# A change to a kernel

A Trainium2 kernel in Tile. Each change is traced through the code before it is run; then its result is given, and at the end why.

## The inputs

From the reference program:

~~~python
D_MODEL = 2048
BATCH = 1
SEQ = 512
DEPTH = 1
GRID_W = 64
ROPE_THETA = 10000.0
Q_BLOCK = 128
HEAD_DIM = 128
GQA_Q_HEADS = 8
GQA_KV_HEADS = 2
MLA_HEADS = 8
MLA_Q_RANK = 512
MLA_KV_RANK = 512
MLA_NOPE_DIM = 128
MLA_ROPE_DIM = 64
MLA_V_DIM = 128
N_BRANCHES = 2
D_FF = ((8 * D_MODEL + 3 * 256 - 1) // (3 * 256)) * 256
DEEPNORM_ALPHA = (2.0 * DEPTH) ** 0.25
DEEPNORM_BETA = (8.0 * DEPTH) ** -0.25
LN_EPS = 1e-5
RMS_EPS = 1e-6
GQA_Q_COLS = GQA_Q_HEADS * HEAD_DIM
GQA_KV_COLS = GQA_KV_HEADS * HEAD_DIM
GATE_COLS = N_BRANCHES * D_MODEL
IN_SIZES = [GQA_Q_COLS, GQA_KV_COLS, GQA_KV_COLS, MLA_Q_RANK, MLA_KV_RANK, MLA_ROPE_DIM, GATE_COLS]
IN_SPLITS = list(np.cumsum(IN_SIZES)[:-1].tolist())
IN_COLS = sum(IN_SIZES)
kernel_name = "hybrid_gqa_mla_gated_deepnorm_encoder"
_first_inputs = setup_inputs
_narrow_inputs = setup_inputs
~~~

The reference program's inputs, by name, type and shape:

~~~text
x: float32 [1, 512, 2048]
c: float32 [1, 2048]
w_ada: float32 [1, 2048, 12288]
b_ada: float32 [1, 12288]
w_in: float32 [1, 2048, 6720]
b_gates: float32 [1, 4096]
gqa_q_gain: float32 [1, 128]
gqa_k_gain: float32 [1, 128]
mla_q_gain: float32 [1, 512]
mla_kv_gain: float32 [1, 512]
w_mla_uq: float32 [1, 512, 1536]
w_mla_ukv: float32 [1, 512, 2048]
w_branch_gqa: float32 [1, 1024, 2048]
w_branch_mla: float32 [1, 1024, 2048]
w_out: float32 [1, 2048, 2048]
ln1_g: float32 [1, 2048]
ln1_b: float32 [1, 2048]
w_ffn_gate: float32 [1, 2048, 5632]
w_ffn_up: float32 [1, 2048, 5632]
w_ffn_down: float32 [1, 5632, 2048]
ln2_g: float32 [1, 2048]
ln2_b: float32 [1, 2048]
~~~

## The kernel

This version passes the check below. Parts that the changes do not touch are left out, as marked.

~~~python
import math
from contextlib import ExitStack
import numpy as np
import concourse.bass as bass
import concourse.tile as tile
from concourse import mybir
from concourse.masks import make_identity
from concourse._compat import with_exitstack
F32 = mybir.dt.float32
F32R = mybir.dt.float32r
AF = mybir.ActivationFunctionType
ALU = mybir.AluOpType
AX = mybir.AxisListType.X
PSUM = bass.MemoryType.PSUM
DRAM = bass.MemoryType.DRAM
P = 128
S = 512
D = 2048
KT = D // P
NT = S // P
FF = 5632
LAT = 512
LT = LAT // P
HD = 128
RD = 64
ALPHA = 2.0 ** 0.25
LN_EPS = 1e-5
RMS_EPS = 1e-6
GATE0 = 2624
N_EARLY = 12
BG_TOK, BG_GATES, BG_MLA, BG_MERGE = (1, 2.5, 5, 1.5)
N_SPLIT = 2
SH_STEP = 1
FILL = (2, 1, 1)
# ... lines 35 to 37 left out
XN_DVE = (1, 1, 1, 1)
H2_DVE = 0
@with_exitstack
def block_kernel(ctx: ExitStack, tc: tile.TileContext, x, c, w_ada, b_ada, w_in, b_gates, gqa_q_gain, gqa_k_gain,
# ... lines 42 to 49 left out
    def push(name, side, bufs=1, **kw):
        cm = tc.tile_pool(name=name, bufs=bufs, side=side, **kw)
        pool = cm.__enter__()
        stacks[side].append((name, cm))
        return pool
    def pop(name, side):
        top, cm = stacks[side].pop()
        assert top == name, (top, name)
        cm.__exit__(None, None, None)
    const = push("const", "left")
    stream = push("stream", "left")
    psum = ctx.enter_context(tc.tile_pool(name="psum", bufs=1, space=PSUM))
    dram = ctx.enter_context(tc.tile_pool(name="dram", bufs=1, space=DRAM))
    def bank(tag):
        return psum.tile([P, 512], F32, tag=tag, name="ps_" + tag, bufs={"g": 2, "s": 4, "t": 2}[tag])
    def mm3(ps, a, b, start, stop):
        (ah, al), (bh, bl) = a, b
        nc.tensor.matmul(ps, lhsT=ah, rhs=bh, start=start, stop=False)
        nc.tensor.matmul(ps, lhsT=ah, rhs=bl, start=False, stop=False)
        nc.tensor.matmul(ps, lhsT=al, rhs=bh, start=False, stop=stop)
    last = {}
    def raw_tile():
        return stream.tile([P, 1024], F32, tag="raw", name="raw", bufs=4)
    def load_raw(w, r0, nk, c0, n, src=raw_tile):
        raw = src()
        v = raw[:, :nk * n].rearrange("p (k n) -> p k n", k=nk)
        last["dma"] = nc.sync.dma_start(out=v, in_=w[r0:r0 + nk * P, c0:c0 + n].rearrange("(k p) n -> p k n", p=P))
        return raw, v
    def split(src, n):
        h = stream.tile([P, 1024], F32R, tag="wh", name="wh", bufs=4)
        l = stream.tile([P, 1024], F32R, tag="wl", name="wl", bufs=4)
        nc.scalar.copy(out=h[:, :n], in_=src)
        nc.vector.tensor_tensor(out=l[:, :n], in0=src, in1=h[:, :n], op=ALU.subtract)
        return h, l
    def load_split(w, r0, nk, c0, n):
        raw, _ = load_raw(w, r0, nk, c0, n)
        h, l = split(raw[:, :nk * n], nk * n)
        return (h[:, :nk * n].rearrange("p (k n) -> p k n", k=nk), l[:, :nk * n].rearrange("p (k n) -> p k n", k=nk))
    def pair(hl, *idx):
        return hl[0][idx], hl[1][idx]
    ident = const.tile([P, P], F32, name="ident")
    make_identity(nc, ident)
    ones = const.tile([P, P], F32, name="ones")
    nc.vector.memset(ones, 1.0)
    neghalf = const.tile([P, 4], F32, name="neghalf")
    nc.gpsimd.memset(neghalf, -0.5)
    bcols = const.tile([P, P], F32, name="bcols")
    vcols = const.tile([P, 2 * LT], F32, name="vcols")
    csil = const.tile([P, KT], F32, name="csil")
    modc = const.tile([P, 4 * KT], F32, name="modc")
    SHIFT1, SCALE1, SHIFT2, SCALE2 = 0, KT, 2 * KT, 3 * KT
    gbias = const.tile([P, 32], F32, name="gbias")
    qgain = const.tile([P, HD], F32, name="qgain")
    kgain = const.tile([P, HD], F32, name="kgain")
    tab_m = const.tile([P, NT, 2, RD], F32, name="tab_m")
    yg_d = dram.tile([8, P, S], F32, name="yg_d")
    gates_d = dram.tile([32, P, S], F32, name="gates_d")
    rows_d = dram.tile([2, D], F32, name="rows_d")
    h2_d = dram.tile([4, P, 4, S], F32, name="h2_d")
    x2_d = dram.tile([NT, P, D], F32, name="x2_d")
    hid_d = dram.tile([FF // (2 * P), P, 4, 256], F32, name="hid_d")
    set1_d = dram.tile([FF // (2 * P), P, 3, 256], F32, name="set1_d")
    set2_d = dram.tile([FF // (2 * P), P, 4, 256], F32, name="set2_d")
# ... lines 113 to 116 left out
    vrow = ph0.tile([KT, P], F32, name="vrow")
    nc.sync.dma_start(out=vrow, in_=c[0].rearrange("(j p) -> j p", p=P))
    xt = []
    for t in range(NT):
        a = xp0.tile([P, D], F32, name=f"xt{t}")
# ... lines 122 to 124 left out
    brow = ph0.tile([P, P], F32, name="brow")
    nc.scalar.dma_start(out=brow[0:96, :], in_=b_ada[0].rearrange("(j p) -> j p", p=P))
    nc.scalar.dma_start(out=brow[96:128, :], in_=b_gates[0].rearrange("(j p) -> j p", p=P))
    grow = ph0.tile([2 * LT, P], F32, name="grow")
# ... lines 129 to 140 left out
    def rstd_of(pool, var, eps, n=1, scale=None):
        r = pool.tile([P, 4], F32, tag="rstd", name="rstd", bufs=8)
        if scale is None:
            nc.gpsimd.tensor_scalar(out=r[:, :n], in0=var, scalar1=eps, scalar2=None, op0=ALU.add)
        else:
            nc.gpsimd.tensor_scalar(out=r[:, :n], in0=var, scalar1=scale, scalar2=eps, op0=ALU.mult, op1=ALU.add)
        nc.gpsimd.tensor_tensor(out=r[:, :n], in0=r[:, :n], in1=neghalf[:, :n], op=ALU.pow)
        return r
    def ln_stats(pool, st):
        mv = pool.tile([P, 2], F32, tag="mv", name="mv", bufs=8)
        nc.vector.bn_aggr(out=mv, in_=st)
        return mv, rstd_of(pool, mv[:, 1:2], LN_EPS)
    small = const
    xnT_all = ph0.tile([P, KT, S], F32, name="xnT")
    xnT = [xnT_all[:, k, :] for k in range(KT)]
    for t in range(NT):
        st = small.tile([P, 4, 6], F32, tag="bn", name="bn", bufs=8)
# ... lines 158 to 167 left out
    def bg_tile():
        return bgp["pool"].tile([P, 1024], F32, tag="braw", name="braw", bufs=3)
    def matvec(units, vec, n, done, src, ahead, pat="VA"):
        pool, nb = (bgp["pool"], 1) if ahead else (ph0, 2)
        acc = pool.tile([P, 512], F32, tag="acc", name="acc", bufs=nb)
        acc2 = pool.tile([P, 512], F32, tag="acc2", name="acc2", bufs=nb)
# ... lines 174 to 177 left out
        for w, r0, nk, c0 in units:
# ... lines 179 to 182 left out
            for k in range(nk):
# ... lines 184 to 193 left out
                else:
                    dst = acc2 if first[1] else pool.tile([P, 512], F32, tag="tmp", name="tmp", bufs=2)
# ... lines 196 to 210 left out
    def acc_columns(acc, n):
        ps = bank("t")
        for m in range(n // P):
            nc.tensor.matmul(ps[:, m:m + 1], lhsT=acc[:, m * P:(m + 1) * P], rhs=ones[:, 0:1], start=True, stop=True)
        return ps
    def ada_units(mod, kt0, n):
        nk = 1024 // n
        return [(w_ada, u * nk * P, nk, mod * D + kt0 * P) for u in range(KT // nk)]
    def ada_cols(mod, kt0, n, dst, plus1, src=None, ahead=0, pat="VA"):
        def done(acc):
            m = n // P
            ps = acc_columns(acc, n)
            o = modc[:, dst + kt0:dst + kt0 + m]
            b0 = 16 * mod + kt0
            nc.vector.tensor_tensor(out=o, in0=ps[:, 0:m], in1=bcols[:, b0:b0 + m], op=ALU.add)
            if plus1:
                nc.vector.tensor_scalar(out=o, in0=o, scalar1=1.0, scalar2=None, op0=ALU.add)
        return matvec(ada_units(mod, kt0, n), csil, n, done, src or bg_tile, ahead, pat)
    def ada_row(mod, j, dst):
        def done(acc):
            ps = bank("t")
            nc.tensor.matmul(ps, lhsT=ones, rhs=acc, start=True, stop=True)
            r = bgp["pool"].tile([P, 512], F32, tag="tmp", name="row", bufs=2)[0:1, :]
            nc.scalar.dma_start(out=r, in_=b_ada[0:1, mod * D + j * 512:mod * D + (j + 1) * 512])
            nc.vector.tensor_tensor(out=r, in0=ps[0:1, :], in1=r, op=ALU.add)
            nc.scalar.dma_start(out=rows_d[dst:dst + 1, j * 512:(j + 1) * 512], in_=r)
        return matvec(ada_units(mod, 4 * j, 512), csil, 512, done, bg_tile, 1)
    def gate_bias(p):
        def done(acc):
            ps = acc_columns(acc, 256)
            nc.vector.tensor_tensor(out=gbias[:, 2 * p:2 * p + 2], in0=ps[:, 0:2], in1=gbias[:, 2 * p:2 * p + 2], op=ALU.add)
        return matvec([(w_in, u * 512, 4, GATE0 + 256 * p) for u in range(4)], modc[:, SHIFT1:SHIFT1 + KT], 256, done, bg_tile, 1)
    def run_all(g):
        for _ in g:
            pass
    hT = [(ht_pool.tile([P, S], F32R, name=f"hTh{k}"), ht_pool.tile([P, S], F32R, name=f"hTl{k}")) for k in range(KT)]
    def scale_h(k):
        sc = modc[:, SCALE1 + k:SCALE1 + k + 1]
        h, l = hT[k]
        nc.scalar.mul(h, xnT[k], sc)
        nc.vector.scalar_tensor_tensor(out=l, in0=xnT[k], scalar=sc, in1=h.bitcast(F32), op0=ALU.mult, op1=ALU.subtract)
    def shift_h(k):
        sc = modc[:, SCALE1 + k:SCALE1 + k + 1]
        sh = modc[:, SHIFT1 + k:SHIFT1 + k + 1]
        h, l = hT[k]
        nc.vector.tensor_scalar(out=xnT[k], in0=xnT[k], scalar1=sc, scalar2=sh, op0=ALU.mult, op1=ALU.add)
        nc.scalar.copy(out=h, in_=xnT[k])
        nc.vector.tensor_tensor(out=l, in0=xnT[k], in1=h, op=ALU.subtract)
    def store_gate(ct, ps):
        g = gst.tile([P, S], F32, tag="gst", name="gst", bufs=3)
        nc.scalar.copy(out=g, in_=ps)
        nc.scalar.dma_start(out=gates_d[ct], in_=g)
    def gate_load(p, q):
        return load_split(w_in, q * 512, 4, GATE0 + 256 * p, 256)
    def gate_mm(hl, q, banks, ks=range(4)):
        for i in range(2):
            for k in ks:
                kt = 4 * q + k
                mm3(banks[i], pair(hl, slice(None), k, slice(i * P, (i + 1) * P)), hT[kt], kt == 0, kt == KT - 1)
    def gate_unit(p, q, banks):
        gate_mm(gate_load(p, q), q, banks)
    turn = [0]
    def any_tile():
        turn[0] += 1
        tag = ("raw", "wh", "wl")[turn[0] % 3]
        return stream.tile([P, 1024], F32, tag=tag, name="raw", bufs=4)
    def lead_tile():
        return lead.tile([P, 1024], F32, tag="lraw", name="lraw", bufs=8)
    def six():
        return [bank("s") for _ in range(4)] + [bank("g") for _ in range(2)]
    def steps(g, n):
        for _ in range(n):
            next(g, None)
    def scale_all(q):
        for k in range(4):
            scale_h(4 * q + k)
    def shift_all(q):
        for k in range(4):
            shift_h(4 * q + k)
# ... lines 290 to 345 left out
    def bg_all():
        for j in range(4):
            yield from ada_row(2, j, 0)
        for p in range(N_EARLY // 2):
            yield from gate_bias(p)
        for j in range(4):
            yield from ada_row(5, j, 1)
        for j in range(4):
            yield from ada_cols(4, 4 * j, 512, SCALE2, True, ahead=1)
        for j in range(4):
            yield from ada_cols(3, 4 * j, 512, SHIFT2, False, ahead=1)
    bg = bg_all()
    debt = [0.0]
    def bg_step(n):
        debt[0] += n
        while debt[0] >= 1.0:
            debt[0] -= 1.0
            next(bg, None)
    gq = push("gq", "right")
    p1 = push("p1", "right")
    tab_g = p1.tile([P, NT, 2, HD], F32, name="tab_g")
    nc.scalar.dma_start(out=tab_g, in_=rope_g)
    def tok_chunk(c0, n, banks):
        step = 2 if n <= 512 else 1
        for u in range(KT // step):
            hl = load_split(w_in, u * step * P, step, c0, n)
            for t in range(NT):
                for k in range(step):
                    kt = u * step + k
                    mm3(banks[t][:, :n], pair(hT[kt], slice(None), slice(t * P, (t + 1) * P)), pair(hl, slice(None), k),
                        kt == 0, kt == KT - 1)
            yield
    def rope(v, tab, nh, hd, tmp, eng=nc.gpsimd):
        n = nh * hd
        qv = v.rearrange("p (h i e) -> p h i e", h=nh, e=2)
        tv = tmp[:, :n].rearrange("p (h i e) -> p h i e", h=nh, e=2)
        sv = tab[:, 1, :].rearrange("p (i e) -> p i e", e=2)
        cv = tab[:, 0, :].unsqueeze(1).broadcast_to([P, nh, hd])
        q3 = v.rearrange("p (h d) -> p h d", h=nh)
        for e in range(2):
            eng.tensor_tensor(out=tv[:, :, :, e], in0=qv[:, :, :, 1 - e],
                                    in1=sv[:, :, e].unsqueeze(1).broadcast_to([P, nh, hd // 2]), op=ALU.mult)
        nc.vector.tensor_tensor(out=q3, in0=q3, in1=cv, op=ALU.mult)
        nc.vector.tensor_tensor(out=v, in0=v, in1=tmp[:, :n], op=ALU.add)
    def sumsq(pool, tag, src, nh, hd):
        ss = small.tile([P, 4], F32, tag="ss", name="ss", bufs=8)
        junk = pool.tile([P, 512], F32, tag=tag, name="junk", bufs=4)
        for h in range(nh):
            nc.scalar.activation(out=junk[:, :hd], in_=src[:, h * hd:(h + 1) * hd], func=AF.Square, accum_out=ss[:, h:h + 1])
        return ss
    def head_rstd(ev, nh):
        ss = sumsq(p1, "junk", ev, nh, HD)
        return rstd_of(small, ss[:, :nh], RMS_EPS, nh, 1.0 / HD)
    def head_norm_rope(ev, nh, gain, t, r):
        for h in range(nh):
            v = ev[:, h * HD:(h + 1) * HD]
            nc.vector.scalar_tensor_tensor(out=v, in0=v, scalar=r[:, h:h + 1], in1=gain, op0=ALU.mult, op1=ALU.mult)
        tmp = p1.tile([P, 512], F32, tag="tmp", name="rtmp", bufs=3)
        rope(ev[:, :nh * HD], tab_g[:, t], nh, HD, tmp)
    def transpose4(evs, c0, ps, rows=P):
        for t in range(NT):
            nc.tensor.transpose(ps[:rows, t * P:(t + 1) * P], evs[t][:, c0:c0 + rows], ident)
    kT = [(gq.tile([P, S], F32R, name=f"kTh{i}"), gq.tile([P, S], F32R, name=f"kTl{i}")) for i in range(2)]
    vG = [(gq.tile([P, 256], F32R, name=f"vGh{t}"), gq.tile([P, 256], F32R, name=f"vGl{t}")) for t in range(NT)]
    qT = [gq.tile([P, S], F32, name=f"qT{h}") for h in range(8)]
    def evac(pool, banks, n):
        evs = []
        for t in range(NT):
            ev = pool.tile([P, 576], F32, tag="ev", name="ev", bufs=4)
            nc.scalar.copy(out=ev[:, :n], in_=banks[t][:, :n])
            evs.append(ev)
        return evs
    def chunk_then(chunk, at, pending, rate):
        for i, _ in enumerate(chunk):
            bg_step(rate)
            if i == at and pending is not None:
                pending()
# ... lines 423 to 430 left out
        def tr():
            for i in range(2):
                ps = bank("t")
                transpose4(evs, i * HD, ps)
                h, l = kT[i]
                nc.scalar.copy(out=h, in_=ps)
                nc.vector.tensor_tensor(out=l, in0=ps, in1=h, op=ALU.subtract)
        return tr
    def post_q(banks, h0):
        evs = evac(p1, banks, 512)
        rs = [head_rstd(evs[t], 4) for t in range(NT)]
        for t in range(NT):
            head_norm_rope(evs[t], 4, qgain, t, rs[t])
        def tr():
            for i in range(4):
                ps = bank("t")
                transpose4(evs, i * HD, ps)
                nc.scalar.copy(out=qT[h0 + i], in_=ps)
        return tr
# ... lines 450 to 457 left out
    pend = post_q(banks, 4)
    def gate_units(pairs):
        for p in pairs:
            b = [bank("g"), bank("g")]
            for q in range(4):
                gate_unit(p, q, b)
                yield
            for i in range(2):
                store_gate(2 * p + i, b[i])
    fill = gate_units(range(N_EARLY // 2, 15))
    def fill_step(n):
        for _ in range(n):
            if next(fill, 1) is None:
                bg_step(BG_GATES)
# ... lines 472 to 474 left out
    def softmax(pool, sps, scale):
        ps_ = []
        for t in range(NT):
            mx = small.tile([P, 1], F32, tag="mx", name="mx", bufs=8)
            nc.vector.tensor_reduce(out=mx, in_=sps[t], axis=AX, op=ALU.max, negate=True)
            nb = small.tile([P, 1], F32, tag="nb", name="nb", bufs=8)
            nc.vector.tensor_scalar(out=nb, in0=mx, scalar1=scale, scalar2=None, op0=ALU.mult)
            p = pool.tile([P, S], F32, tag="p", name="p", bufs=4)
            sm = small.tile([P, 1], F32, tag="sm", name="sm", bufs=8)
            nc.scalar.activation(out=p, in_=sps[t], func=AF.Exp, bias=nb, scale=scale, accum_out=sm)
            rs = small.tile([P, 1], F32, tag="rs", name="rs", bufs=8)
# ... lines 486 to 489 left out
    def transpose_p(pool, pt, half):
        o = []
        for jp in range(2):
# ... lines 493 to 497 left out
            h = pool.tile([P, S], F32R, tag="pth", name="pth", bufs=4)
            l = pool.tile([P, S], F32R, tag="ptl", name="ptl", bufs=4)
# ... lines 500 to 503 left out
    def pv(ptT, vs):
        ps = bank("s")
        for half in range(2):
            for j in range(NT):
                mm3(ps[:, half * 256:(half + 1) * 256], vs[j], ptT[half][j], j == 0, j == NT - 1)
        return ps
    at1 = push("at1", "right")
    gscale = HD ** -0.5
    for h in range(8):
        qh = at1.tile([P, S], F32R, tag="qh", name="qh", bufs=2)
        ql = at1.tile([P, S], F32R, tag="ql", name="ql", bufs=2)
# ... lines 515 to 528 left out
        yt = gst.tile([P, S], F32, tag="gst", name="yt", bufs=3)
# ... lines 530 to 536 left out
    qlat = [(lat.tile([P, S], F32R, name=f"qlh{k}"), lat.tile([P, S], F32R, name=f"qll{k}")) for k in range(LT)]
    kvlat = [(lat.tile([P, S], F32R, name=f"kvh{k}"), lat.tile([P, S], F32R, name=f"kvl{k}")) for k in range(LT)]
    krh = lat.tile([P, S], F32R, name="krh")
    krl = lat.tile([P, S], F32R, name="krl")
    qs = [lat.tile([P, S], F32R, name=f"qs{h}") for h in range(8)]
    def lat_norm(evs):
        for t in range(NT):
            ss = sumsq(lw, "s4", evs[t], 1, LAT)
            r = rstd_of(small, ss[:, 0:1], RMS_EPS, 1, 1.0 / LAT)
            nc.vector.tensor_scalar(out=evs[t][:, :LAT], in0=evs[t][:, :LAT], scalar1=r[:, 0:1], scalar2=None, op0=ALU.mult)
    def lat_tr(evs, dst, g0):
        for k in range(LT):
            ps = bank("t")
            transpose4(evs, k * P, ps)
            gcol = vcols[:, g0 + k:g0 + k + 1]
            h, l = dst[k]
            nc.scalar.mul(h, ps, gcol)
            nc.vector.scalar_tensor_tensor(out=l, in0=ps, scalar=gcol, in1=h.bitcast(F32), op0=ALU.mult, op1=ALU.subtract)
# ... lines 555 to 560 left out
    evk = [lw.tile([P, 576], F32, tag="ev", name="ev", bufs=4) for _ in range(NT)]
# ... lines 562 to 569 left out
    for t in range(NT):
        tmp = lw.tile([P, 512], F32, tag="tmp", name="rtmp", bufs=2)
        rope(evk[t][:, 512:576], tab_m[:, t], 1, RD, tmp)
        kr = lw.tile([P, 512], F32, tag="s4", name="kr", bufs=4)
# ... lines 574 to 581 left out
    for u in range(2):
        raw = stream.tile([P, 1024], F32, tag="raw", name="raw", bufs=4)
# ... lines 584 to 595 left out
    for t in range(NT):
        tmp = lw.tile([P, 512], F32, tag="tmp", name="rtmp", bufs=2)
# ... lines 598 to 609 left out
    def slots(pool, c):
        big = [[pool.tile([P, 4, 512], F32R, tag=f"{c}{x}{g}", name=f"{c}{x}{g}") for x in "hl"] for g in range(2)]
        return big, [(big[i // 4][0][:, i % 4, :], big[i // 4][1][:, i % 4, :]) for i in range(8)]
# ... lines 613 to 615 left out
    def mtile(tag):
        return (mh.tile([P, S], F32R, tag=tag + "h", name=tag + "h", bufs=2),
                mh.tile([P, S], F32R, tag=tag + "l", name=tag + "l", bufs=2))
    def evac_hl(dst, ps):
        nc.scalar.copy(out=dst[0], in_=ps)
        nc.vector.tensor_tensor(out=dst[1], in0=ps, in1=dst[0], op=ALU.subtract)
    class Proj:
        pass
    def proj_qk(o, w):
        uq, uk = w
        ps = bank("g")
        for k in range(LT):
            mm3(ps, pair(uq, slice(None), k), qlat[k], k == 0, k == LT - 1)
        o.q = mtile("qn")
        evac_hl(o.q, ps)
        ps = bank("g")
        for k in range(LT):
            mm3(ps, pair(uk, slice(None), k), kvlat[k], k == 0, k == LT - 1)
        o.k = mtile("kn")
        evac_hl(o.k, ps)
    def qk_w(h):
        return load_split(w_mla_uq, 0, 4, h * 192, 128), load_split(w_mla_ukv, 0, 4, h * 256, 128)
    def v_w(i):
        raw = raw_tile()
        v = raw.rearrange("p (k h d) -> p k h d", k=4, h=2)
        for e in range(2):
            c0 = (2 * i + e) * 256 + P
            nc.sync.dma_start(out=v[:, :, e, :], in_=w_mla_ukv[:, c0:c0 + P].rearrange("(k p) d -> p k d", p=P))
        h, l = split(raw, 1024)
        return h.rearrange("p (k n) -> p k n", k=4), l.rearrange("p (k n) -> p k n", k=4)
    def proj_v(vs, w, t, ps):
        for k in range(LT):
            mm3(ps[:, (t % 2) * 256:(t % 2 + 1) * 256], pair(kvlat[k], slice(None), slice(t * P, (t + 1) * P)),
                pair(w, slice(None), k), k == 0, k == LT - 1)
        if t % 2 == 1:
            a = (mh.tile([P, S], F32R, tag="vmh", name="vmh", bufs=4), mh.tile([P, S], F32R, tag="vml", name="vml", bufs=4))
            evac_hl(a, ps)
            vs.append(a)
# ... lines 654 to 661 left out
    for half in range(2):
        hs = range(4 * half, 4 * half + 4)
        st4 = []
        for t in range(NT):
            s4 = lw.tile([P, 512], F32, tag="s4", name="s4", bufs=4)
# ... lines 667 to 718 left out
    for h in range(8):
        a = (yp.tile([P, S], F32R, name=f"yGh{h}"), yp.tile([P, S], F32R, name=f"yGl{h}"))
        yt = mw.tile([P, S], F32, tag="yt", name="yt", bufs=2)
# ... lines 722 to 725 left out
    for p in range(8):
# ... lines 727 to 737 left out
        for i in range(2):
            ct = 2 * p + i
            gt = []
            for br in range(2):
                g = mw.tile([P, S], F32, tag="gl", name="gl", bufs=4)
# ... lines 743 to 760 left out
    x2 = [xp.tile([P, D], F32, name=f"x2_{t}") for t in range(NT)]
    wo = push("wo", "right")
    gate1 = wo.tile([P, D], F32, name="gate1")
    g1 = wo.tile([P, D], F32, name="g1")
    b1 = wo.tile([P, D], F32, name="b1")
    big_a, h2 = slots(a_pool, "A")
    h2g = list(big_a)
    def neg_mean_rstd(mv, r):
        nb = small.tile([P, 1], F32, tag="nmr", name="nmr", bufs=8)
        nc.vector.tensor_scalar(out=nb, in0=mv[:, 0:1], scalar1=r[:, 0:1], scalar2=-1.0, op0=ALU.mult, op1=ALU.mult)
        return nb
    def affine(v, j, mv, r, nb, g, b, dve):
        if dve:
            nc.vector.scalar_tensor_tensor(out=v, in0=v, scalar=mv[:, 0:1], in1=g, op0=ALU.subtract, op1=ALU.mult)
            nc.vector.scalar_tensor_tensor(out=v, in0=v, scalar=r[:, 0:1], in1=b, op0=ALU.mult, op1=ALU.add)
        else:
            nc.scalar.activation(out=v, in_=v, func=AF.Identity, scale=r[:, 0:1], bias=nb)
            nc.vector.tensor_tensor(out=v, in0=v, in1=g, op=ALU.mult)
            nc.gpsimd.tensor_tensor(out=v, in0=v, in1=b, op=ALU.add)
    def ln1(t, st):
        mv, r = ln_stats(small, st)
        nb = neg_mean_rstd(mv, r)
        st2 = small.tile([P, 4, 6], F32, tag="bn", name="bn", bufs=8)
        for j in range(4):
            cs = slice(j * 512, (j + 1) * 512)
            v = x2[t][:, cs]
            affine(v, j, mv, r, nb, g1[:, cs], b1[:, cs], LN1_DVE[j])
            nc.vector.bn_stats(out=st2[:, j, :], in_=v)
        mv2, r2 = ln_stats(small, st2)
        nb2 = neg_mean_rstd(mv2, r2)
        xn = []
        for j in range(4):
            a = wo.tile([P, 512], F32, tag="xn", name="xn", bufs=4)
# ... lines 794 to 796 left out
            else:
                nc.scalar.activation(out=a, in_=v, func=AF.Identity, scale=r2[:, 0:1], bias=nb2)
            xn.append(a)
        return xn
    def h2_from(xn, t):
        if len(h2g) == 2:
            big_m, hm = slots(m0, "M")
            h2g.extend(big_m)
            h2.extend(hm)
        sl = slice(t * P, (t + 1) * P)
        for k4 in range(4):
# ... lines 808 to 810 left out
            tmp = wo.tile([P, 512], F32, tag="tmp", name="mt", bufs=2)
# ... lines 812 to 823 left out
    def out_half(half, hooks):
        sts = [small.tile([P, 4, 6], F32, tag="bn", name="bn", bufs=8) for _ in range(2)]
        for cc in range(4):
            cs = slice(cc * 512, (cc + 1) * 512)
            bb = [bank("s") for _ in range(2)]
            for u in range(8):
                hl = load_split(w_out, u * 256, 2, cc * 512, 512)
                if half == 0 and u in (2, 4, 6):
                    dst, src = {2: (gate1, rows_d[0]), 4: (g1, ln1_g[0]), 6: (b1, ln1_b[0])}[u]
                    with tc.issue_after(last["dma"].ins):
                        nc.sync.dma_start(out=dst[:, cs], in_=src[cs].partition_broadcast(P))
                if u in (3, 5):
                    t = 2 * half + (u - 3) // 2
                    with tc.issue_after(last["dma"].ins):
                        nc.sync.dma_start(out=x2[t][:, cs], in_=x2d[t * P:(t + 1) * P, cs])
                for i in range(2):
                    for k in range(2):
# ... lines 841 to 843 left out
                        mm3(bb[i], (mh_[:, sl], ml_[:, sl]), pair(hl, slice(None), k), kt == 0, kt == KT - 1)
                if (cc, u) in hooks:
                    hooks[cc, u]()
            for i in range(2):
                t = 2 * half + i
                tmp = wo.tile([P, 512], F32, tag="tmp", name="otmp", bufs=2)
                nc.vector.tensor_tensor(out=tmp, in0=bb[i], in1=gate1[:, cs], op=ALU.mult)
                nc.vector.scalar_tensor_tensor(out=x2[t][:, cs], in0=x2[t][:, cs], scalar=ALPHA, in1=tmp, op0=ALU.mult, op1=ALU.add)
                nc.vector.bn_stats(out=sts[i][:, cc, :], in_=x2[t][:, cs])
        return sts
    sts0 = out_half(0, {})
    xns = {}
    def start_ln(t, sts):
        xns[t] = ln1(t, sts[t % 2])
    start_ln(0, sts0)
    hooks = {(1, 3): lambda: (h2_from(xns[0], 0), start_ln(1, sts0)), (3, 3): lambda: h2_from(xns[1], 1)}
    sts1 = out_half(1, hooks)
    pop("m1", "left")
    sw = push("sw", "left")
    def etile():
        return sw.tile([P, 4, 256], F32, tag="eg", name="eg", bufs=2)
    SLOT = ((3, 1), (0, 2))
    def gu_units(f0, banks, cols, pcols=slice(None)):
        for w, bb in ((w_ffn_gate, banks[0:2]), (w_ffn_up, banks[2:4])):
            for q in range(4):
                hl = load_split(w, q * 512, 4, f0 * P, 256)
                for i in range(2):
                    for k in range(4):
                        kt = 4 * q + k
                        mm3(bb[i][:, pcols], pair(hl, slice(None), k, slice(i * P, (i + 1) * P)), pair(h2[kt], slice(None), cols),
                            kt == 0, kt == KT - 1)
    lead_hid = [etile() for _ in range(N_SPLIT)]
    def gu_half(g, half):
        cols = slice(half * 256, (half + 1) * 256)
        bb = [bank("s") for _ in range(2)]
        gu_units(2 * g, [bb[0][:, 0:256], bb[1][:, 0:256], bb[0][:, 256:512], bb[1][:, 256:512]], cols, slice(0, 256))
        for i in range(2):
            sg = lead_hid[g][:, SLOT[i][half], :]
            nc.scalar.activation(out=sg, in_=bb[i][:, 0:256], func=AF.Silu)
            nc.vector.tensor_tensor(out=sg, in0=sg, in1=bb[i][:, 256:512], op=ALU.mult)
    def store_hid(g, e):
        nc.scalar.dma_start(out=hid_d[g], in_=e)
    start_ln(2, sts1)
# ... lines 887 to 891 left out
    for t in range(NT):
        nc.scalar.dma_start(out=x2_d[t], in_=x2[t])
    pop("wo", "right")
    pop("xp", "right")
    sop = push("sop", "right")
    sh = sop.tile([P, KT // 2, 4, 256], F32R, name="sh")
    sl_ = sop.tile([P, KT // 2, 4, 256], F32R, name="sl")
    def token_sums(j):
        v = sw.tile([P, 2, 2, 256], F32, tag="tt", name="hv", bufs=2)
        nc.sync.dma_start(out=v.rearrange("p e h n -> p e (h n)"), in_=h2_d[j // 2][:, 2 * (j % 2):2 * (j % 2) + 2, :])
        ss = sw.tile([P, 4, 256], F32, tag="eu", name="ss", bufs=1)
        nc.gpsimd.tensor_tensor(out=ss[:, 0], in0=v[:, 0, 1], in1=v[:, 1, 1], op=ALU.add)
        nc.gpsimd.tensor_tensor(out=ss[:, 2], in0=v[:, 0, 1], in1=v[:, 0, 0], op=ALU.subtract)
        nc.vector.tensor_tensor(out=ss[:, 1], in0=ss[:, 0], in1=v[:, 0, 0], op=ALU.subtract)
        nc.vector.tensor_tensor(out=ss[:, 3], in0=v[:, 1, 0], in1=ss[:, 1], op=ALU.subtract)
        nc.scalar.copy(out=sh[:, j], in_=ss)
        nc.vector.tensor_tensor(out=sl_[:, j], in0=ss, in1=sh[:, j], op=ALU.subtract)
    for j in range(KT // 2):
        token_sums(j)
    for g in range(N_SPLIT):
        gu_half(g, 1)
        store_hid(g, lead_hid[g])
    def weight_sums(w, f0, u):
        raw, _ = load_raw(w, u * 512, 4, f0 * P, 256)
        b = raw.rearrange("p (j b n) -> p j b n", j=2, b=4)
        hr = sw.tile([P, 2, 3, P], F32R, tag="hr", name="hr", bufs=2)
        lr = sw.tile([P, 2, 3, P], F32R, tag="lr", name="lr", bufs=2)
        nc.scalar.copy(out=hr, in_=b[:, :, 1:4, :])
        nc.vector.tensor_tensor(out=lr, in0=b[:, :, 1:4, :], in1=hr, op=ALU.subtract)
        t = sw.tile([P, 2, 4, P], F32, tag="tt", name="tt", bufs=2)
        nc.gpsimd.tensor_tensor(out=t[:, :, 0:2, :], in0=b[:, :, 0:1, :].broadcast_to([P, 2, 2, P]), in1=b[:, :, 1:3, :], op=ALU.subtract)
        nc.gpsimd.tensor_tensor(out=t[:, :, 2, :], in0=b[:, :, 2, :], in1=t[:, :, 0, :], op=ALU.subtract)
        nc.gpsimd.tensor_tensor(out=t[:, :, 3, :], in0=b[:, :, 3, :], in1=t[:, :, 2, :], op=ALU.subtract)
        h, l = split(t.rearrange("p j b n -> p (j b n)"), 1024)
        return hr, lr, h.rearrange("p (j b n) -> p j b n", j=2, b=4), l.rearrange("p (j b n) -> p j b n", j=2, b=4)
    PRODUCTS = ((3, 0, True, 0, (0, 0), None), (0, 0, True, 2, (1, 0), None), (2, 1, True, 1, None, 3), (1, 1, True, -1, None, 0),
                (1, 0, False, -2, None, 2), (0, 1, False, -3, None, 1), (2, 0, False, -4, (1, 1), None))
    def strassen(w, f0, tags, hook=None):
        bk = [bank(tag) for tag in tags]
        for u in range(4):
            hr, lr, ht, lt = weight_sums(w, f0, u)
            if hook is not None and u > 0:
                hook(u - 1)
            for c, half, first, b0, tok, si in PRODUCTS:
                for i in range(2):
# ... lines 937 to 941 left out
                    else:
                        ap = (sh[:, j, si, :], sl_[:, j, si, :])
                    mm3(bk[c][:, half * 256:(half + 1) * 256], wp, ap, j == 0 and first, j == KT // 2 - 1 and (c == 3 or not first))
        return [x.rearrange("p (h n) -> p h n", h=2) for x in bk]
    def combine(e, bk):
        nc.scalar.copy(out=e[:, 2], in_=bk[3][:, 0])
        nc.vector.tensor_tensor(out=e[:, 0:2], in0=bk[0], in1=e[:, 2:3].broadcast_to([P, 2, 256]), op=ALU.add)
        nc.vector.tensor_tensor(out=e[:, 2:4], in0=bk[1], in1=e[:, 1:2].broadcast_to([P, 2, 256]), op=ALU.add)
        nc.vector.tensor_tensor(out=e[:, 1], in0=bk[1][:, 1], in1=e[:, 2], op=ALU.add)
        nc.vector.tensor_tensor(out=e[:, 2:4], in0=bk[2], in1=e[:, 2:4], op=ALU.add)
    N_PAIR = FF // (2 * P)
    GROUPS = [[2, 3, 4, 5, 6, 7, 8, 9, 10, 11, 12, 13]]
    PLAIN = [[0, 1, 14, 15], [16, 17, 18, 19]]
    N_LAST = 2
    by_sums = [g for grp in GROUPS for g in grp]
    RING = [(a_pool, "Ah0"), (a_pool, "Al0"), (a_pool, "Ah1"), (a_pool, "Al1"),
            (m0, "Mh0"), (m0, "Ml0"), (m0, "Mh1"), (m0, "Ml1")]
    place = [0, 0]
    def ring_tile(dt=F32R):
        pool, tag = RING[place[0] % len(RING)]
        place[0] += 1
        return pool.tile([P, 4, 512], dt, tag=tag, name=tag)
    extra_tiles = []
    def half_tile():
        place[1] += 1
        if extra_tiles and place[1] % 2:
            return extra_tiles[0].tile([P, 1024], F32, tag="tp", name="tp", bufs=4)
        return raw_tile()
    def load_set(arr, g, n):
        v = half_tile()[:, :n * 256].rearrange("p (b n) -> p b n", b=n)
        nc.sync.dma_start(out=v, in_=arr[g])
        tl = ring_tile()
        nc.scalar.copy(out=tl[:, 0:n, 0:256], in_=v)
        nc.vector.tensor_tensor(out=tl[:, 0:n, 256:512], in0=v, in1=tl[:, 0:n, 0:256], op=ALU.subtract)
        return tl
    def block(tl, b, i):
        return tl[:, b, i * P:(i + 1) * P], tl[:, b, 256 + i * P:256 + (i + 1) * P]
    set1, set2, plain_hid = {}, {}, {}
    def need1(g):
        set1[g] = load_set(set1_d, g, 3)
    def need2(g):
        set2[g] = load_set(set2_d, g, 4)
    def hidden_sums(g, eg, e):
        nc.gpsimd.tensor_tensor(out=e[:, 0], in0=eg[:, 1], in1=eg[:, 2], op=ALU.add)
        nc.gpsimd.tensor_tensor(out=e[:, 1], in0=e[:, 0], in1=eg[:, 3], op=ALU.subtract)
        nc.gpsimd.tensor_tensor(out=e[:, 2], in0=eg[:, 1], in1=eg[:, 3], op=ALU.subtract)
        nc.gpsimd.tensor_tensor(out=e[:, 3], in0=eg[:, 0], in1=e[:, 1], op=ALU.subtract)
        nc.scalar.dma_start(out=set1_d[g][:, 0:2, :], in_=e[:, 0:2])
        nc.scalar.dma_start(out=set1_d[g][:, 2, :], in_=eg[:, 3])
        for b, (t, k) in enumerate(((eg, 0), (e, 2), (eg, 2), (e, 3))):
            nc.scalar.dma_start(out=set2_d[g][:, b, :], in_=t[:, k])
    first = GROUPS[0]
    def early(u):
        need1(first[u])
    for g in range(N_SPLIT, N_PAIR):
# ... lines 997 to 1001 left out
        eu = sw.tile([P, 4, 256], F32, tag="eu", name="eu", bufs=1)
        combine(eu, bk)
        nc.vector.tensor_tensor(out=eg, in0=eg, in1=eu, op=ALU.mult)
        if g in by_sums:
            hidden_sums(g, eg, eu)
        else:
            store_hid(g, eg)
    pop("sw", "left")
    dr = push("dr", "left")
    RING += [(dr, f"D{i}") for i in range(4)]
    pop("sop", "right")
    xp = push("xp", "right")
    x2 = [xp.tile([P, D], F32, name=f"x3_{t}") for t in range(NT)]
    fw = push("fw", "right")
    gate2 = fw.tile([P, D], F32, name="gate2")
    extra_tiles.append(fw)
    turn8 = [0]
    def dbank():
        turn8[0] += 1
        return bank("ssssggtt"[(turn8[0] - 1) % 8])
    def quad(v, c):
        return v.rearrange("p (h q n) -> p h q n", h=2, q=2)[:, :, c, :]
    def w_rows(g, parity, c):
        r0 = g * 256 + parity * P
        return quad(w_ffn_down[r0:r0 + P, :], c)
    def weights1(g, c):
        a, b = half_tile(), half_tile()
        av, bv = a.rearrange("p (b n) -> p b n", b=2), b[:, :512]
        nc.sync.dma_start(out=av, in_=w_rows(g, 0, c))
        nc.sync.dma_start(out=bv, in_=w_rows(g, 1, c)[:, 1, :])
        nc.gpsimd.tensor_tensor(out=av[:, 1], in0=av[:, 1], in1=av[:, 0], op=ALU.subtract)
        nc.gpsimd.tensor_tensor(out=bv, in0=bv, in1=av[:, 1], op=ALU.subtract)
        ah, al = split(a, 1024)
        bh, bl = split(bv, 512)
        return ((2, (ah[:, :512], al[:, :512])), (1, (bh[:, :512], bl[:, :512])), (0, (ah[:, 512:], al[:, 512:])))
    def weights2(g, c):
        a, b = half_tile(), half_tile()
        av, bv = a.rearrange("p (b n) -> p b n", b=2), b.rearrange("p (b n) -> p b n", b=2)
        for j in range(2):
            nc.sync.dma_start(out=av[:, j], in_=w_rows(g, 1, c)[:, 1 - j, :])
            nc.sync.dma_start(out=bv[:, j], in_=w_rows(g, 0, c)[:, 1 - j, :])
        nc.gpsimd.tensor_tensor(out=bv, in0=bv, in1=av, op=ALU.subtract)
        nc.vector.tensor_tensor(out=bv[:, 1], in0=bv[:, 0], in1=bv[:, 1], op=ALU.subtract)
        ah, al = split(a, 1024)
        bh, bl = split(b, 1024)
        return ((3, (ah[:, :512], al[:, :512])), (0, (ah[:, 512:], al[:, 512:])), (1, (bh[:, :512], bl[:, :512])),
                (2, (bh[:, 512:], bl[:, 512:])))
    later = []
    LAG = 3
    def tick(fn):
        later.append(fn)
        if len(later) > LAG:
            f = later.pop(0)
            if f is not None:
                f()
    def products(pairs, sets, weights, c, step):
        bk = None
        for u, g in enumerate(pairs):
            ws = weights(g, c)
            if bk is None:
                bk = [dbank() for _ in range(2 * len(ws))]
            step(u, False)
            for j, (b, w) in enumerate(ws):
                for i in range(2):
                    mm3(bk[2 * j + i], block(sets[g], b, i), w, u == 0, u == len(pairs) - 1)
            step(u, True)
        return bk
    def tmp_tile():
        return fw.tile([P, 512], F32, tag="tmp", name="dtmp", bufs=3)
    def add(eng, v, ps):
        eng.tensor_tensor(out=v, in0=ps, in1=v, op=ALU.add)
    def convert(c, ts=range(NT)):
        for t in ts:
            zv = quad(x2[t], c)
            xc = half_tile().rearrange("p (b n) -> p b n", b=2)
            nc.scalar.dma_start(out=xc, in_=quad(x2_d[t], c))
            nc.gpsimd.tensor_tensor(out=zv, in0=zv, in1=quad(gate2, c), op=ALU.mult)
            nc.vector.scalar_tensor_tensor(out=zv, in0=xc, scalar=ALPHA, in1=zv, op0=ALU.mult, op1=ALU.add)
    def strassen_down(gi, following):
        pairs = GROUPS[gi]
        n = len(pairs)
        def z(half, ch, i, c):
            return x2[2 * half + i][:, ch * 1024 + c * 512:ch * 1024 + (c + 1) * 512]
        following = list(following)
        for c in range(2):
            def step(u, done):
                if gi == 0 and c == 0:
                    if not done and u + 3 < n:
                        need1(pairs[u + 3])
                    if done and u == 4:
                        for cc in range(4):
                            cs = slice(cc * 512, (cc + 1) * 512)
                            nc.scalar.dma_start(out=gate2[:, cs], in_=rows_d[1][cs].partition_broadcast(P))
                if done:
                    tick((lambda g=pairs[u]: need2(g)) if c == 1 else None)
            bk = products(pairs, set1, weights1, c, step)
            if gi == 0:
                for i in range(2):
                    nc.scalar.copy(out=z(0, 0, i, c), in_=bk[i])
                for i in range(2):
                    nc.vector.tensor_tensor(out=z(1, 0, i, c), in0=bk[2 + i], in1=z(0, 0, i, c), op=ALU.add)
                for i in range(2):
                    nc.vector.tensor_tensor(out=z(0, 1, i, c), in0=bk[4 + i], in1=z(1, 0, i, c), op=ALU.add)
                    nc.scalar.copy(out=z(1, 1, i, c), in_=z(0, 1, i, c))
            else:
                for i in range(2):
                    p1 = tmp_tile()
                    nc.scalar.copy(out=p1, in_=bk[i])
                    add(nc.gpsimd, z(0, 0, i, c), p1)
                    nc.vector.tensor_tensor(out=p1, in0=bk[2 + i], in1=p1, op=ALU.add)
                    add(nc.gpsimd, z(1, 0, i, c), p1)
                    nc.vector.tensor_tensor(out=p1, in0=bk[4 + i], in1=p1, op=ALU.add)
                    add(nc.gpsimd, z(0, 1, i, c), p1)
                    add(nc.gpsimd, z(1, 1, i, c), p1)
        final = gi == len(GROUPS) - 1
        for c in range(2):
            def step(u, done):
                if done:
                    tick(following.pop(0) if following and c == 1 else None)
                if done and c == 1 and final and u % 2 and u // 2 < NT:
                    convert(0, [u // 2])
            bk = products(pairs, set2, weights2, c, step)
            for i in range(2):
                add(nc.vector, z(0, 1, i, c), bk[i])
            for i in range(2):
                add(nc.vector, z(0, 0, i, c), bk[2 + i])
            for i in range(2):
                add(nc.vector, z(1, 0, i, c), bk[4 + i])
                add(nc.vector, z(1, 1, i, c), bk[4 + i])
            for i in range(2):
                add(nc.vector, z(1, 0, i, c), bk[6 + i])
        return following
    class Hid:
        def __init__(self, h, l):
            self.h, self.l = h, l
        def at(self, i, t):
            s = slice((t % 2) * P, (t % 2 + 1) * P)
            return self.h[:, SLOT[i][t // 2], s], self.l[:, SLOT[i][t // 2], s]
    def load_hid(g):
        e = half_tile().rearrange("p (c n) -> p c n", c=4)
        nc.sync.dma_start(out=e, in_=hid_d[g])
        tl = ring_tile()
        h, l = [tl[:, 2 * x:2 * x + 2, :].rearrange("p a (b n) -> p (a b) n", b=2) for x in range(2)]
        nc.scalar.copy(out=h, in_=e)
        nc.vector.tensor_tensor(out=l, in0=e, in1=h, op=ALU.subtract)
        plain_hid[g] = Hid(h, l)
    def down(pairs, cols, following):
        following = list(following)
        for n, cc in enumerate(cols):
            cs = slice(cc * 512, (cc + 1) * 512)
            bb = [dbank() for _ in range(NT)]
            for u, g in enumerate(pairs):
                hl = load_split(w_ffn_down, g * 256, 2, cc * 512, 512)
                for t in range(NT):
                    for k in range(2):
                        mm3(bb[t], plain_hid[g].at(k, t), pair(hl, slice(None), k), u == 0 and k == 0, u == len(pairs) - 1 and k == 1)
                tick(following.pop(0) if following and n == 3 else None)
            for t in range(NT):
                tmp = tmp_tile()
                nc.vector.tensor_tensor(out=tmp, in0=bb[t], in1=gate2[:, cs], op=ALU.mult)
# ... lines 1162 to 1165 left out
    def load_last(cc, u):
        def fn():
            raw, v = load_raw(w_ffn_down, (gl + u) * 256, 2, cc * 512, 512, half_tile)
            tl = ring_tile()
            nc.gpsimd.tensor_tensor(out=v, in0=v, in1=gate2[:, cc * 512:(cc + 1) * 512].unsqueeze(1).broadcast_to([P, 2, 512]), op=ALU.mult)
            nc.scalar.copy(out=tl[:, 0:2, :], in_=v)
            nc.vector.tensor_tensor(out=tl[:, 2:4, :], in0=v, in1=tl[:, 0:2, :], op=ALU.subtract)
            for k in range(2):
                wl[cc, 2 * u + k] = (tl[:, k, :], tl[:, 2 + k, :])
        return fn
    g2, b2 = [], []
    def load_affine(dst, src):
        def fn():
            tl = ring_tile(F32)
            for j in range(4):
                dst.append(tl[:, j, :])
                nc.scalar.dma_start(out=tl[:, j, :], in_=src[0, j * 512:(j + 1) * 512].partition_broadcast(P))
        return fn
    queue = [lambda g=g: load_hid(g) for grp in PLAIN + [[gl, gl + 1]] for g in grp]
    queue += [load_last(cc, u) for cc in range(4) for u in range(N_LAST)]
    queue += [load_affine(g2, ln2_g), load_affine(b2, ln2_b)]
    for gi in range(len(GROUPS)):
        if gi + 1 < len(GROUPS):
            left = strassen_down(gi, [lambda g=g: need1(g) for g in GROUPS[gi + 1]])
            assert not left
        else:
            spare = len(RING) - len(GROUPS[gi])
            for f in queue[:spare]:
                tick(f)
            queue = strassen_down(gi, queue[spare:])
    if PLAIN:
        convert(1)
        for grp in PLAIN:
            queue = down(grp, (0, 2, 1, 3), queue)
    while later:
        f = later.pop(0)
        if f is not None:
            f()
    for f in queue:
        f()
    if not PLAIN:
        convert(1)
    for t in range(NT):
        st = small.tile([P, 4, 6], F32, tag="bn", name="bn", bufs=8)
        for cc in range(4):
            ps = dbank()
            for k in range(4):
                mm3(ps, plain_hid[gl + k // 2].at(k % 2, t), wl[cc, k], k == 0, k == 3)
            v = x2[t][:, cc * 512:(cc + 1) * 512]
            nc.vector.tensor_tensor(out=v, in0=ps, in1=v, op=ALU.add)
            nc.vector.bn_stats(out=st[:, cc, :], in_=v)
        mv, r = ln_stats(small, st)
        nb = neg_mean_rstd(mv, r)
        for j in range(4):
            cs = slice(j * 512, (j + 1) * 512)
            v = x2[t][:, cs]
            affine(v, j, mv, r, nb, g2[j], b2[j], t == NT - 1 and j != 3)
            nc.sync.dma_start(out=out2d[t * P:(t + 1) * P, cs], in_=v)
    for side in ("left", "right"):
        while stacks[side]:
            pop(stacks[side][-1][0], side)
_INS = ["x", "c", "w_ada", "b_ada", "w_in", "b_gates", "gqa_q_gain", "gqa_k_gain", "mla_q_gain", "mla_kv_gain",
        "w_mla_uq", "w_mla_ukv", "w_branch_gqa", "w_branch_mla", "w_out", "ln1_g", "ln1_b",
        "w_ffn_gate", "w_ffn_up", "w_ffn_down", "ln2_g", "ln2_b"]
def _rope_tables(dim):
    quarter = dim // 4
    inv = np.float32(10000.0) ** (-np.arange(quarter, dtype=np.float32) / np.float32(quarter))
    tok = np.arange(S)
    ang = np.concatenate([(tok // 64).astype(np.float32)[:, None] * inv, (tok % 64).astype(np.float32)[:, None] * inv], axis=1)
    cos, sin = np.cos(ang).astype(np.float32), np.sin(ang).astype(np.float32)
    tab = np.stack([np.repeat(cos, 2, axis=1), np.stack([-sin, sin], axis=-1).reshape(S, dim)])
    return tab.reshape(2, NT, P, dim).transpose(2, 1, 0, 3)
def kernel(**inputs):
# ... lines 1239 to 1243 left out
    for name, a in given:
        a = np.ascontiguousarray(a)
        arrays[f"in_{name}_dram"] = a
        args.append(nc.dram_tensor(f"in_{name}_dram", a.shape, mybir.dt.from_np(a.dtype), kind="ExternalInput").ap())
    args.append(nc.dram_tensor("out_0_dram", (1, S, D), F32, kind="ExternalOutput").ap())
# ... lines 1249 to 1253 left out
~~~

## The check

Each version is built for the chip and then run in the instruction-level simulator with its race detector on. The run must end, and the outputs must be finite and agree with the reference within bounds. A version can fail by a data race, a semaphore race, a deadlock, NaN or inf, wrong values, a read of memory that it has not written, or a refusal by the build. The simulator fills memory that was never written with NaN and refuses most reads of bytes that still belong to an earlier tile. Tile gives a tile its slot at its first write; tiles of one tag take their slots in the order in which the code first writes them, while other ready work may be reordered; a deadlock over slots is found when the kernel is built.

## Change 1, to the kernel above

~~~diff
--- before.py
+++ after.py
@@ -910,7 +910,6 @@
         token_sums(j)
     for g in range(N_SPLIT):
         gu_half(g, 1)
-        store_hid(g, lead_hid[g])
     def weight_sums(w, f0, u):
         raw, _ = load_raw(w, u * 512, 4, f0 * P, 256)
         b = raw.rearrange("p (j b n) -> p j b n", j=2, b=4)
@@ -950,8 +949,8 @@
         nc.vector.tensor_tensor(out=e[:, 1], in0=bk[1][:, 1], in1=e[:, 2], op=ALU.add)
         nc.vector.tensor_tensor(out=e[:, 2:4], in0=bk[2], in1=e[:, 2:4], op=ALU.add)
     N_PAIR = FF // (2 * P)
-    GROUPS = [[2, 3, 4, 5, 6, 7, 8, 9, 10, 11, 12, 13]]
-    PLAIN = [[0, 1, 14, 15], [16, 17, 18, 19]]
+    GROUPS = [[2, 3, 4, 5, 6, 7, 8, 9, 10, 11, 12, 13], [0, 1, 14, 15, 16, 17, 18, 19]]
+    PLAIN = []
     N_LAST = 2
     by_sums = [g for grp in GROUPS for g in grp]
     RING = [(a_pool, "Ah0"), (a_pool, "Al0"), (a_pool, "Ah1"), (a_pool, "Al1"),
@@ -990,6 +989,8 @@
         nc.scalar.dma_start(out=set1_d[g][:, 2, :], in_=eg[:, 3])
         for b, (t, k) in enumerate(((eg, 0), (e, 2), (eg, 2), (e, 3))):
             nc.scalar.dma_start(out=set2_d[g][:, b, :], in_=t[:, k])
+    for g in range(N_SPLIT):
+        hidden_sums(g, lead_hid[g], sw.tile([P, 4, 256], F32, tag="eu", name="eu", bufs=1))
     first = GROUPS[0]
     def early(u):
         need1(first[u])
@@ -1074,7 +1075,7 @@
         for t in ts:
             zv = quad(x2[t], c)
             xc = half_tile().rearrange("p (b n) -> p b n", b=2)
-            nc.scalar.dma_start(out=xc, in_=quad(x2_d[t], c))
+            nc.sync.dma_start(out=xc, in_=quad(x2_d[t], c))
             nc.gpsimd.tensor_tensor(out=zv, in0=zv, in1=quad(gate2, c), op=ALU.mult)
             nc.vector.scalar_tensor_tensor(out=zv, in0=xc, scalar=ALPHA, in1=zv, op0=ALU.mult, op1=ALU.add)
     def strassen_down(gi, following):
@@ -1179,7 +1180,7 @@
             tl = ring_tile(F32)
             for j in range(4):
                 dst.append(tl[:, j, :])
-                nc.scalar.dma_start(out=tl[:, j, :], in_=src[0, j * 512:(j + 1) * 512].partition_broadcast(P))
+                nc.sync.dma_start(out=tl[:, j, :], in_=src[0, j * 512:(j + 1) * 512].partition_broadcast(P))
         return fn
     queue = [lambda g=g: load_hid(g) for grp in PLAIN + [[gl, gl + 1]] for g in grp]
     queue += [load_last(cc, u) for cc in range(4) for u in range(N_LAST)]
~~~

### Trace

1. The hunks, in order.
 - `store_hid(g, lead_hid[g])` is removed for g = 0, 1, so `hid_d[0..1]` is no longer written.
 - `GROUPS` gains `[0, 1, 14, ..., 19]` (8 pairs) and `PLAIN` becomes empty. This touches `by_sums`, the set1/set2 loads, `RING` positions and the `queue`.
 - `hidden_sums` is called for g = 0, 1 with a new `eu` tile (bufs=1), writing `set1_d` and `set2_d`.
 - The `xc` load in `convert` moves from scalar to sync.
 - The loads in `load_affine` move from scalar to sync.

2. Do any readers of `hid_d[0]` or `hid_d[1]` remain? `load_hid` is queued for `PLAIN + [[gl, gl + 1]]`, now only gl and gl+1. The definition of `gl` is left out; `N_LAST = 2` and the 22 pairs with 0..19 already grouped leave 20 and 21. These are not in `by_sums`, so the g loop stores them with `store_hid`. The removed store has no reader.

3. Are the sums of pairs 0 and 1 written before use? `gu_half(g, 0)` presumably lies in the left-out stretch; `gu_half(g, 1)` is printed and fills `SLOT[i][1]`, blocks 1 and 2. `hidden_sums` reads blocks 0..3 of `lead_hid[g]` and writes `e` 0..3 in the order 0, 1, 2, 3, each read following its write. All four operations are GpSimd on SBUF operands, as in the loop. The `eu` tag has one slot: the `ss` users precede, each `hidden_sums` tile ends with its DMAs, and the loop's `eu` follows. The `eg` tag has two slots, freed after those same DMAs. This closes.

4. Do the sync DMAs break anything? Both are plain copies of matching float32 shapes, HBM to SBUF, and the Trainium skill lists plain transfers under SP as well as ACT. Completion is ordered by Tile's dependencies, not by queue position.

5. Group 1 arithmetic: the `else` branch copies `bk[i]` into `p1`, adds on GpSimd from SBUF `p1` into `x2`, and lets VectorE add one PSUM operand at a time. GpSimd never touches PSUM. `convert(0, [u // 2])` fires at u = 1, 3, 5, 7 for t = 0..3, on c = 0 columns whose adds were issued before the c = 1 loop. `convert(1)` runs under `if not PLAIN`. This closes.

6. Ring positions, group 0. `RING` has 8 entries, then 12 with D0..D3. `early` presumably supplies the first three set1 tiles, the rest come through `need1(pairs[u + 3])`: places 0..11, indices 0..11. The `need2` calls run with LAG 3: places 12..23, indices 0..11. In the second phase with c = 1, `need1` of group 1 pair k is ticked at u = k and runs at u = k+3: places 24..31, indices 0..7, over set2 tiles already consumed at u = k. Four further None ticks leave three Nones in `later`. No conflict so far.

7. Group 1: `spare = 12 - 8 = 4`. The `queue` is 2 `load_hid` + 8 `load_last` + 2 `load_affine` = 12. `queue[:4]` is ticked: three Nones leave, then `load_hid(20)` runs at place 32, index 8 = D0. The None ticks of c = 0 run `load_hid(21)` at 33 (D1), `load_last(0, 0)` at 34 (D2), `load_last(0, 1)` at 35 (D3). At c = 1 the eight `need2` calls follow at places 36..43, indices 0..7, each over a consumed set1 tile.

8. What takes place 44? In the second phase c = 1, `following.pop(0)` supplies the remaining eight functions. The first, `load_last(1, 0)`, runs at place 44, and 44 mod 12 = 8: D0 again. Does D0 have a second slot? `dr = push("dr", "left")` uses bufs=1, and `ring_tile` passes no bufs, so it has one.

9. Is the D0 tile of pair 20 finished by then? `plain_hid[gl + k // 2].at(k % 2, t)` is read only in the final loop, for t = 0..3 and cc = 0..3. The new tile's first write, `nc.scalar.copy(out=tl[:, 0:2, :], in_=v)`, needs the slot free, hence every one of those matmuls. At cc = 1 those matmuls read `wl[1, 0]` and `wl[1, 1]`, which point into the new tile. Each waits for the other. The next three loads repeat this on D1, D2, D3.

10. Does the old layout explain why this was sound before? There places 24..43 were 8 plain, 2 last hidden (8, 9), 8 weights (10, 11, 0..5), 2 affine (6, 7): only consumed plain tiles were overwritten. The new sequence inserts eight `need2` tiles between the first four persistent tiles and the other eight, and nothing printed moves `place[0]` past 8..11.

11. The slot cycle exists on every schedule and precedes any numeric result. The forecast is a deadlock, found while slots are assigned, first at D0. The other changed places close.

Verdict before the run: it deadlocks (chance of passing: 4 in 100).

### Result

The version deadlocked.

~~~text
DeadlockException: Deadlock detected!
Tile D0_25602 (needed by I-25604, InstTensorCopy from kernel.py::1172) is waiting for a slot of tag 'D0' (without tag= or offset=, a tile's tag is its name) of pool 'dr' (bufs=1); all of that tag's slots are held by D0_24474.
Tile D1_25652 (needed by I-25654, InstTensorCopy from kernel.py::1172) is waiting for a slot of tag 'D1' (without tag= or offset=, a tile's tag is its name) of pool 'dr' (bufs=1); all of that tag's slots are held by D1_24517.
Tile D2_25698 (needed by I-25700, InstTensorCopy from kernel.py::1172) is waiting for a slot of tag 'D2' (without tag= or offset=, a tile's tag is its name) of pool 'dr' (bufs=1); all of that tag's slots are held by D2_24554.
Tile D3_25748 (needed by I-25750, InstTensorCopy from kernel.py::1172) is waiting for a slot of tag 'D3' (without tag= or offset=, a tile's tag is its name) of pool 'dr' (bufs=1); all of that tag's slots are held by D3_24592.
If the tiles on a line above must be live at the same time, raise bufs= for their tag or give some of them another tag.
  line 1250, in kernel: with tile.TileContext(nc, schedule_with_timeline_sim=True) as tc:
~~~

## Trying a fix

Steps 8 and 9 found it: D0_25602 to D3_25748, first written at line 1172, are places 44 to 47 and wait for D0_24474 to D3_24592. The ring must pass its four persistent tiles after the last `need2`; the first remaining `queue` function is that point.

~~~diff
--- before.py
+++ after.py
@@ -1194,5 +1194,9 @@
             for f in queue[:spare]:
                 tick(f)
-            queue = strassen_down(gi, queue[spare:])
+            rest = queue[spare:]
+            def past(f=rest[0]):
+                place[0] += spare
+                f()
+            queue = strassen_down(gi, [past] + rest[1:])
     if PLAIN:
         convert(1)
~~~

All eight `need2` calls run before `past`, so the jump from 44 to 48 leaves their places alone. The last eight functions then take indices 0 to 7, whose set2 tiles of group 1 are consumed at the same u, three steps earlier. Twelve persistent tiles fill twelve slots exactly. No tile or space is added. The left-out lines and the first full run of the second group are the remaining risk. Chance of passing: 88 in 100.

The patched version passed the check.

The run confirms that skipping four places lets the build order every tile and the outputs agree; it was not run on a chip. The patch cures the fault, with no wait added and nothing of the change given up. The skip is no general guard: `ring_tile` still draws blindly, and it fits because four persistent tiles and eight more fill twelve slots. In the forecast, "three steps earlier" holds for five of the eight; the other three run in the closing `while later` loop.

## Why change 1 failed

A single-slot tag may be drawn again only if no use of its old tile waits, directly or through other work, for the new one; the rule comes from Tile's slot allocation. Before the change `spare` was 12 - 12 = 0, so every tile kept for the final loop was drawn after the last `need2`, and the twelve of them took distinct places of the ring.

On a chip. The build stops while the instructions are being ordered, so no program exists and nothing reaches a chip.

The trace in hindsight. Steps 7 to 9 decided it, and the message confirms all four tags.

Three statements are false. Step 10, "only consumed plain tiles were overwritten": places 24 to 35 overwrote consumed set2 tiles, and only 36 to 43 overwrote plain ones. Step 7, "At c = 1 the eight `need2` calls follow": with `LAG` 3, five run there and three in the next loop's `c` = 0; the places 36..43 stand. Step 9, "The next three loads repeat this on D1, D2, D3": only D1 does so through a shared matmul, pairing pair 21 with `wl[1, 2]` and `wl[1, 3]`. D2 and D3 hold the `cc` = 0 weights, which share no matmul with the `cc` = 2 weights that need the slots; they likely stall behind the first cycle.

The left-out definition of `gl` and the left-out call with `early` were presumed in steps 2 and 6, and step 3 presumed `gu_half(g, 0)`; the patched version keeps what steps 2 to 5 examine, and passes.

To carry over. When a change reorders or adds tiles drawn from a round-robin of single-slot tags, list each place modulo the ring length with every reader of its previous tile. Check that no tile is drawn over by one that any of its own readers needs, directly or through other waits; the last reader alone is not enough, since the last reader of pair 20 is at `cc` = 3 and the one that needs the new D0 tile is at `cc` = 1.
